# A change to a kernel

A Trainium2 kernel in raw Bass. Each change is traced through the code before it is run; then its result is given, and at the end why.

## The inputs

From the reference program:

~~~python
D_MODEL = 1024
BATCH = 1
SEQ = 512
DEPTH = 1
DEC_BATCH = 1
DEC_SEQ = 32
PAST_LEN = 256
CHUNK = 64
REC_BLOCK = CHUNK // 4
HG_HEADS = 4
HG_DK = 128
HG_DV = 128
GDN_HEADS = 4
GDN_DK = 128
GDN_DV = 128
CONV_W = 4
D_FF = -(-(8 * D_MODEL) // (3 * 256)) * 256
N_MOD = 6
EPS = 1e-6
HG_QK = HG_HEADS * HG_DK
HG_V = HG_HEADS * HG_DV
GDN_QK = GDN_HEADS * GDN_DK
GDN_V = GDN_HEADS * GDN_DV
CONV_CH = 2 * GDN_QK + GDN_V
IN_SIZES = (HG_QK, HG_QK, HG_V, HG_V, GDN_QK, GDN_QK, GDN_V, GDN_HEADS, GDN_HEADS, GDN_V, D_MODEL, D_MODEL)
D_IN = 2 * HG_QK + 2 * HG_V + 2 * GDN_QK + 2 * GDN_V + 2 * GDN_HEADS + 2 * D_MODEL
kernel_name = "hybrid_hgrn2_gdn_streaming_step"
_drawn_inputs = setup_inputs
def setup_inputs(seed: int = 0) -> dict:
    key = jax.random.key(seed)
    ks = jax.random.split(key, 24)
    nrm = lambda k, shape, scale: jax.random.normal(k, shape, jnp.float32) * scale
    dt = jnp.exp(jax.random.uniform(ks[15], (DEPTH, GDN_HEADS), jnp.float32, math.log(1e-3), math.log(1e-1)))
    return {
        "x_prompt": nrm(ks[0], (BATCH, SEQ, D_MODEL), 1.0),
        "x_sample": nrm(ks[1], (DEC_BATCH, DEC_SEQ, D_MODEL), 1.0),
        "state_hgrn": nrm(ks[2], (DEPTH, DEC_BATCH, HG_HEADS, HG_DK, HG_DV), 0.5),
        "state_gdn": nrm(ks[3], (DEPTH, DEC_BATCH, GDN_HEADS, GDN_DK, GDN_DV), 0.1),
        "state_conv": nrm(ks[4], (DEPTH, DEC_BATCH, CONV_W - 1, CONV_CH), 1.0),
        "c_prompt": nrm(ks[5], (BATCH, D_MODEL), 1.0),
        "c_sample": nrm(ks[6], (DEC_BATCH, D_MODEL), 1.0),
        "w_ada": nrm(ks[7], (DEPTH, D_MODEL, N_MOD * D_MODEL), 0.5 * D_MODEL ** -0.5),
        "b_ada": nrm(ks[8], (DEPTH, N_MOD * D_MODEL), 0.02),
        "norm_mix": 1.0 + nrm(ks[9], (DEPTH, D_MODEL), 0.02),
        "w_in": nrm(ks[10], (DEPTH, D_MODEL, D_IN), D_MODEL ** -0.5),
        "hg_lb": nrm(ks[11], (DEPTH, HG_QK), 1.0),
        "hg_norm": 1.0 + nrm(ks[12], (DEPTH, HG_DV), 0.02),
        "conv_w": nrm(ks[13], (DEPTH, CONV_W, CONV_CH), CONV_W ** -0.5),
        "gdn_a_log": jnp.log(jax.random.uniform(ks[14], (DEPTH, GDN_HEADS), jnp.float32, 1.0, 16.0)),
        "gdn_dt_bias": dt + jnp.log(-jnp.expm1(-dt)),
        "gdn_norm": 1.0 + nrm(ks[16], (DEPTH, GDN_DV), 0.02),
        "w_proj_a": nrm(ks[17], (DEPTH, HG_V, D_MODEL), HG_V ** -0.5),
        "w_proj_b": nrm(ks[18], (DEPTH, GDN_V, D_MODEL), GDN_V ** -0.5),
        "w_out": nrm(ks[19], (DEPTH, D_MODEL, D_MODEL), D_MODEL ** -0.5),
        "norm_ffn": 1.0 + nrm(ks[20], (DEPTH, D_MODEL), 0.02),
        "w_up": nrm(ks[21], (DEPTH, D_MODEL, 2 * D_FF), D_MODEL ** -0.5),
        "w_down": nrm(ks[22], (DEPTH, D_FF, D_MODEL), D_FF ** -0.5),
        "final_norm": 1.0 + nrm(ks[23], (D_MODEL,), 0.02),
    }
def setup_inputs(seed=0):
    import zlib
    import numpy as np
    out = dict(_drawn_inputs(seed))
    spreads = {}
    factors = {'state_hgrn': 4.965, 'hg_norm': 8.0, 'gdn_norm': 8.0, 'norm_ffn': 8.0, 'final_norm': 2.903}
    for name, (base, spread) in spreads.items():
        noise = np.random.default_rng([zlib.crc32(name.encode()), seed]).standard_normal(out[name].shape)
        drawn = base * np.exp(spread * noise) if base else spread * noise
        out[name] = jnp.asarray(drawn.astype(out[name].dtype))
    for name, factor in factors.items():
        out[name] = (out[name] * factor).astype(out[name].dtype)
    return out
~~~

## The kernel

This version passes the check below. Parts that the changes do not touch are left out, as marked.

~~~python
from contextlib import ExitStack
import numpy as np
import concourse.bass as bass
from concourse import mybir
F32 = mybir.dt.float32
F32R = mybir.dt.float32r
U32 = mybir.dt.uint32
ALU = mybir.AluOpType
ACT = mybir.ActivationFunctionType
P = 128
D = 1024
KD = D // P
SEQ, DEC = 512, 32
TOK = SEQ + DEC
HALF = TOK // 2
NH = 4
CONV_W = 4
D_FF = 2816
KF = D_FF // P
QUAD = 32
# ... lines 21 to 23 left out
N_CHUNK = SEQ // P
CHUNKS = N_CHUNK + 1
FILLS = [(0, 1), (2, 3), (4,)]
QSCALE = float(P) ** -0.5
EARLY = 4
THIRDS = [range(0, 3), range(3, 6), range(6, KD)]
# ... lines 30 to 45 stand in the diff
BETWEEN = [
    (('g_x', 0, 0), 1), (('g_y', 0, 2), 1), (('g_y', 0, 4), 4), (('g_y', 0, 6), 2), (('g_u', 0, 0), 3),
# ... lines 48 to 67 left out
ROW = TOK + 8
# ... lines 69 to 76 left out
    def __init__(self, w, nk, src, k0, group, first, last, m=P, cols=None):
        self.w, self.nk, self.src, self.k0, self.group = w, nk, src, k0, group
        self.first, self.last, self.m, self.cols = first, last, m, cols or m
def make_plan(t):
    jobs, groups, plan, quicks = [], [], [], []
    def tile(w, c0, m=P):
        return w[:, c0:c0 + m].rearrange("(k p) m -> p k m", p=P)
    def add(kind, arg, parts):
        g = len(groups)
        for n, part in enumerate(parts):
# ... lines 87 to 92 left out
        add(kind, arg, [dict(w=tile(t["w_in"], c0), nk=KD, src="h", k0=0)])
    def do(name, *arg):
        plan.append((name, *arg))
# ... lines 96 to 142 left out
        left = list(parts)
# ... lines 144 to 159 left out
        plan.extend(s for s in steps if s[0] not in ("job", "half"))
# ... lines 161 to 188 left out
    gagb = lambda: add("gagb", 0, [dict(w=t["w_in"][:, 3584:3584 + 2 * NH].rearrange("(k p) m -> p k m", p=P),
                                         nk=KD, src="h", k0=0, m=QUAD + NH, cols=2 * NH)])
# ... lines 191 to 250 left out
    for k, m, inside, after in (("b", EARLY - 1, O_ORDER[0:1], O_ORDER[1:3]), ("a", EARLY, O_ORDER[3:4], O_ORDER[4:6]),
                                ("b", EARLY, O_ORDER[6:7], O_ORDER[7:8])):
# ... lines 253 to 266 left out
    for m in range(KD):
        add("out", m, [dict(w=tile(t["w_out"], m * P), nk=KD, src="y", k0=0)])
    plan.insert(len(plan) - 1, ("split", len(jobs) + 1))
# ... lines 270 to 275 stand in the diff
        for c0 in (0, D_FF):
# ... lines 277 to 285 stand in the diff
            nxt = u + 1 if u < us[-1] else None
            for p in range(len(PRODUCTS)):
                do("q_mul", u, p)
            if u > us[0]:
                do("q_a", u - 1, 0)
                do("q_hi", u, "d")
# ... lines 292 to 322 left out
            if nxt is not None:
                do("q_hi", nxt, 3)
                do("q_lo", nxt, 3)
            do("q_silu", u, 0)
        do("q_a", us[-1], 0)
        do("q_ahi", us[-1])
        do("q_alo", us[-1])
# ... lines 330 to 352 stand in the diff
        add("down", m, [dict(w=t["w_down"][k0 * P:(k0 + nk) * P, m * P:(m + 1) * P].rearrange("(k p) m -> p k m", p=P),
                             nk=nk, src="a", k0=k0) for k0, nk in ((PART, KD), (PART + KD, KF - PART - KD))])
# ... lines 355 to 360 left out
        plan.extend(s for s in steps if s[0] == "job")
# ... lines 362 to 371 left out
        while plan[at][0] not in stops:
# ... lines 373 to 393 left out
        if plan[n][0] in ("g_norm", "onorm"):
# ... lines 395 to 406 left out
    for before, count in BETWEEN:
        at = next(i for i, x in enumerate(plan) if key(x) == before)
# ... lines 409 to 430 left out
def build(nc, t, outs):
    jobs, groups, plan, quicks = make_plan(t)
# ... lines 433 to 441 left out
    for kind, _, _ in groups:
# ... lines 443 to 445 left out
    split = [i for i in range(len(jobs)) if i not in quick_at]
# ... lines 447 to 451 left out
    ending = len(groups) - 1
# ... lines 453 to 460 left out
    order = [nth(n) for n in range(len(plan))]
# ... lines 462 to 466 left out
    with ctx:
        def sb(name, shape, dt=F32):
            return ctx.enter_context(nc.sbuf_tensor(name, shape, dt))
        def sem(name):
            return ctx.enter_context(nc.semaphore(name))
# ... lines 472 to 479 left out
        mod = sb("mod", [P, 6 * KD, 2])
        gain = sb("gain", [P, 2, KD])
# ... lines 482 to 488 left out
        h_hi = sb("h_hi", [P, KD, ROW], F32R)
        h_lo = sb("h_lo", [P, KD, ROW], F32R)
# ... lines 491 to 495 left out
        val = sb("val", [P, 2, TOK])
        base = (nc.sbuf_base + 31) // 32 * 32
        room = 229344 - base
        where = dict(rec=base, mix=base, ffn=base)
        def at(phase, name, shape, dt=F32, off=None):
            if off is None:
                off = where[phase]
                where[phase] = off + (int(np.prod(shape[1:])) * 4 + 31) // 32 * 32
                assert where[phase] <= base + room, (phase, name, where[phase] - base, room)
            return nc.alloc_sbuf_tensor_at(name, shape, dt, offset=off)
        row, tile = TOK * 4, CHUNKS * 2 * P * 4
        xT = at("rec", "xT", [P, KD, TOK])
# ... lines 508 to 580 left out
        where["mix"] += 2 * KD * row
        o_hi = at("mix", "o_hi", [P, 2 * NH, TOK], F32R)
        o_lo = at("mix", "o_lo", [P, 2 * NH, TOK], F32R)
        gate = at("mix", "gate", [P, 2, TOK])
        ya = at("mix", "ya", [P, 2, TOK])
# ... lines 586 to 591 stand in the diff
        x7_lo = at("ffn", "x7_lo", [P, 7, KP, HALF], F32R)
        x7 = at("ffn", "x7", [P, 7, KP, HALF], off=x7_at + 7 * KP * HALF * 4)
        ytok = at("ffn", "ytok", [P, CHUNKS, D], off=x7_at)
        sum_hi = at("ffn", "sum_hi", [P, 4, KP, P], F32R)
        sum_lo = at("ffn", "sum_lo", [P, 4, KP, P], F32R)
# ... lines 597 to 603 left out
        b12 = at("ffn", "b12", [P, KP, HALF], off=near + 2 * 2 * row)
        w_aside["ffn"] = (at("ffn", "up0_hi", [P, KD, P], F32R, off=near + 3 * 2 * row),
                          at("ffn", "up0_lo", [P, KD, P], F32R, off=near + 3 * 2 * row + KD * P * 4))
        ff_shift = at("ffn", "ff_shift", [P, 2, 2, 2])
        g_act = sq
        partial = nc.alloc_sbuf_tensor_at("partial", [P, 4, HALF], F32, offset=rn_at)
        def a_tile(m):
            j = m if m < PART else m - PART
            return a_near[:, j, :, :] if j < 5 else a_far[:, j - 5, :, :]
# ... lines 613 to 616 left out
        src = dict(h=(h_hi, h_lo), o=(o_hi, o_lo), y=(y_hi, y_lo), h2=(h_hi, h_lo))
# ... lines 618 to 628 left out
        G = ctx.enter_context(nc.psum_tensor("G", [P, 2, 2, 512], F32))
# ... lines 630 to 658 left out
        silu_done = sem("silu_done")
        rn_ready = sem("rn_ready")
        rn_used = sem("rn_used")
        val_ready = sem("val_ready")
        hi_ready = sem("hi_ready")
        lo_ready = sem("lo_ready")
# ... lines 665 to 693 left out
        x_scaled = sem("x_scaled")
        x_shifted = sem("x_shifted")
        x_summed = sem("x_summed")
        x7_hi_done = sem("x7_hi_done")
        x7_lo_done = sem("x7_lo_done")
        sum_ready = dict(pool=sem("sum_ready_pool"), dve=sem("sum_ready_dve"))
        q_hi_done = sem("q_hi_done")
        q_lo_done = sem("q_lo_done")
        q_done = sem("q_done")
        q_kept = sem("q_kept")
        q_out = sem("q_out")
# ... lines 705 to 718 left out
        def bc(ap, n):
            return ap.unsqueeze(len(ap.shape)).broadcast_to([*ap.shape, n])
# ... lines 721 to 727 stand in the diff
            who, k = freed[n]
            eng.wait_ge(bank_user[who], k)
        def wait_slot(eng, g):
            who, k = slot_freed[g]
            eng.wait_ge(slot_user[who], k)
# ... lines 733 to 738 left out
        GROUPS = [slice(0, SEQ), slice(SEQ, TOK)]
# ... lines 740 to 748 left out
        def spot(*step):
            return plan.index(step)
# ... lines 751 to 767 left out
        groups_at = {(kind, arg): g for g, (kind, arg, _) in enumerate(groups)}
# ... lines 769 to 776 left out
            return pair if name[0] == "g" else 2 + pair
        run_first = {}
# ... lines 779 to 798 stand in the diff
            eng.wait_ge(sum_ready[who], len(own) * u + own.index(what) + 1)
        def sum_of(u, what):
# ... lines 801 to 803 left out
        def a_no(u):
            return 4 * KD + quicks[u][1]
# ... lines 806 to 809 left out
        def _(sp):
# ... lines 811 to 814 left out
            def load(i):
                if i - RAW in quick_at:
                    u, h = quick_at[i - RAW]
                    sp.wait_ge(q_lo_done, 6 * u + 5 + h)
# ... lines 819 to 849 left out
        for i, job in enumerate(jobs):
# ... lines 851 to 935 left out
        def _(act):
            steps = [0]
            pend = []
            seen = dict(conv=0, og=0, val=0)
# ... lines 940 to 948 left out
            def split_weights(i):
# ... lines 950 to 959 left out
                    act.wait_ge(job_done, i - 2)
                elif nth_ring[i] >= 2:
# ... lines 962 to 972 stand in the diff
                dst = pend.pop()
                act.wait_ge(cy_ready, seen["conv"])
                loaded[0] = "silu"
                act.activation(dst[:, 0:SEQ], cy[:, 0:SEQ], ACT.Silu)
                act.activation(dst[:, SEQ:TOK], cy[:, SMP:SMP + DEC], ACT.Silu).then_inc(conv_ready, 1)
            def rnorm(n, count):
                q, bank = norms[n], first_fill[n]
                dst = rn[:, q % 2, :]
                ln_exp_tables()
                if q >= 2:
                    act.wait_ge(rn_used, q - 1)
                for k, cols_ in enumerate(GROUPS):
                    act.wait_ge(fill_done, bank + k + 1)
                    act.activation(dst[:, cols_], R[:, (bank + k) % 4, 0:cols_.stop - cols_.start], ACT.Ln,
                                   bias=eps[:, 0:1], scale=1.0 / count).then_inc(bank_user["act"], 1)
                wait_bank(act, bank + 1)
                act.activation(dst, dst, ACT.Exp, scale=-0.5).then_inc(rn_ready, 1)
            def read_banks(n, k0, pieces, func=ACT.Copy, scale=1.0):
                for k, (dst, view) in enumerate(pieces):
                    act.wait_ge(fill_done, first_fill[n] + k0 + k + 1)
# ... lines 993 to 1006 left out
            for n, step in enumerate(plan):
                name, a = step[0], step[1:]
# ... lines 1009 to 1028 stand in the diff
                    hi = quick_weights(u, what)[0]
                    if what == "g":
                        wait_weights(act, i)
                        act.wait_ge(job_done, ring[nth_ring[i] - 2] + 1)
                        act.activation(hi, raw[:, i % RAW, :, :], ACT.Copy).then_inc(q_hi_done, 1)
                    elif what == "d":
# ... lines 1035 to 1037 left out
                        act.activation(hi, raw_block(u, 2, 2), ACT.Copy).then_inc(q_hi_done, 1)
                    else:
                        wait_sum(act, u, what)
                        act.activation(hi, w_sum[:, what - 1, :, :], ACT.Copy).then_inc(q_hi_done, 1)
                elif name == "q_read":
                    u, r = a
                    act.wait_ge(q_done, 7 * u + READS[r] + 1)
# ... lines 1045 to 1051 stand in the diff
                    act.wait_ge(q_out, 3 * u + (3, 1)[h])
                    loaded[0] = "silu"
                    x = q_halves(g_act[:, u % 2, :])[h]
                    act.activation(x, x, ACT.Silu).then_inc(q_silu_done, 1)
                elif name == "q_ahi":
                    v = a_no(a[0])
                    act.wait_ge(val_ready, v + 1)
                    act.activation(a_tile(quicks[a[0]][1])[:, 0, :], val[:, v % 2, :], ACT.Copy).then_inc(hi_ready, 1)
# ... lines 1060 to 1104 left out
                elif name == "h1":
                    act.wait_ge(gain_ready, a[0] + 1)
                    for k in (2 * a[0], 2 * a[0] + 1):
                        seen["val"] += 1
                        for g, cols_ in enumerate(GROUPS):
                            ins = act.activation(h_hi[:, k, cols_], xT[:, k, cols_], ACT.Identity,
                                                 bias=mod[:, k, g:g + 1], scale=gain[:, g, k:k + 1])
# ... lines 1112 to 1180 left out
                elif name == "tail":
# ... lines 1182 to 1194 left out
                    cols_ = slice((KD - 1) * P, D)
# ... lines 1196 to 1210 left out
                elif name == "evac":
                    g = a[0]
                    kind, arg, _ = groups[g]
# ... lines 1214 to 1240 left out
                    elif kind in ("hi", "hq"):
                        pair, h = arg
                        wait_group(act, g)
                        dst = inp[:, pair, h, :]
# ... lines 1245 to 1253 left out
                    elif kind == "og":
                        if arg == NH:
                            act.wait_ge(cy_ready, 12)
                        elif arg == 0:
                            wait_bank(act, last_bank[spot("g_o", 1, 3)])
# ... lines 1259 to 1262 left out
                    elif kind == "gate":
                        k, m = (0, 1)[arg[0] == "b"], arg[1]
                        if m == 0:
                            wait_bank(act, last_bank[spot("g_o", 1, 3)])
# ... lines 1267 to 1269 left out
                        elif m > EARLY:
                            wait_slot(act, groups_at[("pa", "pb")[k], m - 1])
                        wait_group(act, g)
                        loaded[0] = "sigmoid"
                        act.activation(halves(gate_row(k, m)), slot_view(g), ACT.Sigmoid)\
                            .then_inc(slot_user["act"], 1)
                    elif kind == "pa":
                        if arg == 0:
# ... lines 1278 to 1284 stand in the diff
                        for grp, cols_ in enumerate(GROUPS):
# ... lines 1286 to 1296 stand in the diff
            later = []
            seen = dict(val=0, conv=0, u=0, s=0)
# ... lines 1299 to 1304 left out
            def split_weights(i):
                job = jobs[i]
                dve.wait_ge(w_hi_done, nth_split[i] + 1)
                if i == gab:
                    hi, lo = weights(i)
                    for q in range(2):
                        at_ = slice(q * QUAD, q * QUAD + NH)
                        ins = dve.tensor_tensor(lo[:, :, at_], raw[:, i % RAW, :, q * NH:(q + 1) * NH],
                                                hi[:, :, at_].bitcast(F32), ALU.subtract)
                    ins.then_inc(w_lo_done, 1)
                    return
                hi, lo = (w[:, 0:job.nk, 0:job.m] for w in weights(i))
                dve.tensor_tensor(lo, raw[:, i % RAW, 0:job.nk, 0:job.m], hi.bitcast(F32),
# ... lines 1318 to 1340 stand in the diff
            def bank(n, k):
                dve.wait_ge(fill_done, first_fill[n] + k + 1)
                return (first_fill[n] + k) % 4
            def copy_packed(n, dst, mask, lv):
# ... lines 1345 to 1366 left out
            for n, step in enumerate(plan):
                name, a = step[0], step[1:]
                if name in ("job", "duo", "split_next"):
                    if a[-1] == out0:
                        low_parts()
                    if follows.get(a[-1]) not in (None, *early) and (name == "split_next" or a[-1] not in woven):
# ... lines 1373 to 1401 stand in the diff
                    u, what = a
                    i = quicks[u][0]
# ... lines 1404 to 1409 left out
                    dve.tensor_tensor(w_sum[:, what - 1, :, :], *sum_of(u, what), ALU.add).then_inc(sum_ready["dve"], 1)
                elif name == "q_lo":
# ... lines 1412 to 1418 stand in the diff
                    dve.tensor_tensor(lo, x, hi.bitcast(F32), ALU.subtract).then_inc(q_lo_done, 1)
                elif name == "q_c12":
                    u = a[0]
                    low_parts()
                    dve.wait_ge(q_done, 7 * u + 4)
                    dve.wait_ge(q_kept, 4 * u + 3)
                    dve.tensor_tensor(q_halves(g_act[:, u % 2, :])[1], q_bank(u, "y"), partial[:, 2, :], ALU.add)\
                        .then_inc(q_out, 1)
                elif name == "q_c22":
                    u = a[0]
                    dve.wait_ge(q_kept, 4 * u + 4)
                    dve.tensor_tensor(q_halves(val[:, a_no(u) % 2, :])[1], partial[:, 3, :], partial[:, 1, :], ALU.add)\
                        .then_inc(q_out, 1)
                elif name == "q_c11":
                    u = a[0]
                    dve.wait_ge(q_done, 7 * u + 6)
                    dve.tensor_tensor(q_halves(g_act[:, u % 2, :])[0], q_bank(u, "z"), partial[:, 0, :], ALU.add)\
                        .then_inc(q_out, 1)
                elif name == "q_a":
# ... lines 1438 to 1440 left out
                    if h:
                        dve.wait_ge(q_out, 3 * u + 2)
# ... lines 1443 to 1446 left out
                elif name == "q_alo":
                    v = a_no(a[0])
                    hi, lo = (a_tile(quicks[a[0]][1])[:, part, :] for part in range(2))
# ... lines 1450 to 1497 left out
                elif name == "ada_part":
                    u, g = a
                    half = u // ADA_TILES
# ... lines 1501 to 1662 left out
                elif name in ("g_o", "h_o"):
# ... lines 1664 to 1674 left out
                    for h in range(2):
# ... lines 1676 to 1678 left out
                        else:
                            last = (c + 1) * P - 1 if c < N_CHUNK else TOK - 1
# ... lines 1681 to 1715 left out
                elif name == "o_sq":
                    hd = a[0]
                    wait_bank(dve, last_bank[spot("h_o" if hd < NH else "g_o", hd % NH // 2, 3)])
# ... lines 1719 to 1724 left out
                elif name == "ogate":
# ... lines 1726 to 1730 left out
                    wait_slot(dve, groups_at["og", hd])
                    dve.tensor_tensor(x, o[:, hd, :], og_row(hd), ALU.mult).then_inc(val_ready, 1)
                    low_parts(1)
                elif name == "last":
                    if a[0] == 0:
                        dve.wait_ge(half_done, 1)
                    else:
                        wait_group(dve, ending)
                    whole, spans = LAST[a[0]]
                    m = KD - 1
                    for grp, span in enumerate(spans):
                        start = span.start - whole.start
                        ins = dve.scalar_tensor_tensor(xT[:, m, span], G[:, ending % 2, a[0], start:start + span.stop - span.start],
                                                       mod[:, 5 * KD + m, grp:grp + 1], xT[:, m, span], ALU.mult, ALU.add)
                    link(ins)
                    span = whole
                    dve.tensor_tensor(sq[:, 0, span], xT[:, m, span], xT[:, m, span], ALU.mult).then_inc(acc_ready, 1)
                    if a[0] == 0:
                        dve.wait_ge(fill_done, last_bank[spot("y_t", m - 2)] + 1)
                    dve.tensor_scalar(val[:, m % 2, span], xT[:, m, span],
                                      vT[:, NA + VB["final"] + m:NA + VB["final"] + m + 1], None,
                                      ALU.mult).then_inc(yT_ready, 1)
                elif name == "tail":
                    dve.wait_ge(tok_rn, a[0] + 1)
                    wait_bank(dve, last_bank[spot("y_t", KD - 2)])
                    for c in TAIL[a[0]][::2]:
                        L = length(c)
                        dve.tensor_scalar(ytok[0:L, c, 0:D - P], ytok[0:L, c, 0:D - P], rn_tok[0:L, 2 * c:2 * c + 1], None,
                                          ALU.mult).then_inc(y_scaled["dve"], 1)
# ... lines 1760 to 1766 stand in the diff
                        dve.wait_ge(sp_log, 1)
                        dve.tensor_scalar(vec4[:, 3:4], vec4[:, 2:3], -1.0, None, ALU.mult)
                        ga = acc[0:NH, :]
                        dve.tensor_scalar(rows[:, 0, :], ga, vec4[:, 0:1], 0.0, ALU.add, ALU.max)
                        link(dve.tensor_scalar(rows[:, 1, :], ga, vec4[:, 0:1], None, ALU.add))
                        dve.scalar_tensor_tensor(rows[:, 1, :], rows[:, 0, :], -2.0, rows[:, 1, :], ALU.mult,
                                                 ALU.add).then_inc(x_rows, 1)
                    elif kind in ("pa", "pb"):
                        wait_group(dve, g)
                        k = 0 if kind == "pa" else 1
                        wait_slot(dve, groups_at["gate", ("ab"[k], arg)])
# ... lines 1778 to 1782 left out
                        if kind == "pa":
                            x = new_val(y_hi[:, arg, :], y_lo[:, arg, :])
                            dve.tensor_tensor(x, ya[:, 0, :], ya[:, 1, :], ALU.add).then_inc(val_ready, 1)
                    elif g != ending and kind in ("out", "down", "down_a"):
# ... lines 1787 to 1790 left out
                        for grp, half, inside, cols_ in PIECES:
                            ins = dve.scalar_tensor_tensor(xT[:, arg, cols_], G[:, s, half, inside],
                                                           mod[:, v * KD + arg, grp:grp + 1], xT[:, arg, cols_],
                                                           ALU.mult, ALU.add)
# ... lines 1795 to 1801 stand in the diff
                            ins.then_inc(val_ready, 1)
                        if kind != "down_a":
                            add_square(arg, 1 if kind == "out" else 2)
                        if kind == "out" and arg == KD - 1:
                            low_parts()
                        if kind == "down":
                            if arg >= 2:
                                dve.wait_ge(fill_done, last_bank[spot("y_t", arg - 2)] + 1)
# ... lines 1810 to 1812 left out
                    elif kind == "ffg":
                        if arg == 0:
                            mean_rn = rnorm(spot("sums"))
                        wait_group(dve, g)
                        dve.tensor_tensor(halves(g_act[:, arg % 2, :]), slot_view(g), halves(mean_rn), ALU.mult)
# ... lines 1818 to 1832 stand in the diff
            def fill(n, k, products):
                f = first_fill[n] + k
# ... lines 1835 to 1839 left out
            def products(*parts, ks=None):
                for k in range(jobs[parts[0][0]].nk) if ks is None else ks:
                    for i, half in parts:
                        job = jobs[i]
# ... lines 1844 to 1850 stand in the diff
                            pe.wait_ge(lo_ready, need)
                            seen["lo"] = need
                        wh, wl = (w[:, k, 0:job.m] for w in weights(i))
                        xh, xl = moving(job, k, cols_)
# ... lines 1855 to 1875 left out
            def wait_lv(pair, lv):
                wait_bank(pe, last_bank[spot("g_y", pair, lv)])
            pe.wait_ge(ident_in, 16)
            for n, step in enumerate(plan):
                name, a = step[0], step[1:]
                if name == "job":
                    i = a[0]
                    job = jobs[i]
# ... lines 1884 to 1896 stand in the diff
                    else:
                        products((a[0], 1), ks=THIRDS[0] if a[0] in woven else None)
                elif name == "more":
                    products((a[0], a[1]), ks=THIRDS[a[2]])
                elif name == "q_mul":
                    u, p = a
                    first = run_first[u]
                    what, b = PRODUCTS[p]
                    bank = "xyxyxzx"[p]
                    if p == 0:
                        if u < first + 2:
                            wait_slot(pe, groups_before[first] - 2 + u - first)
                        else:
                            pe.wait_ge(val_ready, a_no(u - 2) + 1)
                    elif p == 1 and u > first:
                        pe.wait_ge(q_out, 3 * (u - 1) + 1)
                    elif p == 5:
                        if u == first:
                            wait_slot(pe, groups_before[first] - 1)
                        else:
# ... lines 1917 to 1925 stand in the diff
                    out = q_bank(u, bank)
                    for k in range(KP):
                        wh, wl = hi[:, k, :], lo[:, k, :]
# ... lines 1929 to 1940 left out
                elif name == "first_chunks":
                    wait_slot(pe, jobs[a[0]].group - 2)
# ... lines 1943 to 2169 left out
    low = np.stack([m[0:QUAD, 0:QUAD].T for m in levels[:LAST_SMALL + 1]], 1)
    low = np.tile(low, (P // QUAD, 1, 1)).astype(np.float32)
# ... lines 2172 to 2177 left out
    row = lambda *names: np.concatenate([x[n].reshape(-1, P) for n in names])
# ... lines 2179 to 2208 left out
~~~

## The check

Each version is built for the chip and then run in the instruction-level simulator with its race detector on. The run must end, and the outputs must be finite and agree with the reference within bounds. A version can fail by a data race, a semaphore race, a deadlock, NaN or inf, wrong values, a read of memory that it has not written, or a refusal by the build. The simulator fills memory that was never written with NaN and refuses most reads of bytes that still belong to an earlier tile. The race detector takes semaphore waits and drains, with what follows from them, as order. Queue order serves between TensorE's matmuls and transposes, except in the row-tile case below; on another engine it does not order a compute instruction's write after an earlier compute instruction's read, whatever the distance. It also counts as data races, when nothing orders them, two engines on one PSUM bank and 32-partition quadrant, reads included; two matmuls from different row tiles of one tiling mode into one bank and quadrant; and two Pool instructions in which different Q7 cores both read or both write the same 16 partitions, the cores being counted from each operand's start partition. A wait on an engine's compute instruction covers its earlier compute instructions. Most reads of SBUF or PSUM bytes last written under another tensor's name are refused, padding included.

## Change 1, to the kernel above

~~~diff
--- before.py
+++ after.py
@@ -30,16 +30,22 @@
 PACK = 2 * N_CHUNK
 LAST_SMALL = 4
 STAGES = 4
-PLAIN = 4
+PLAIN = 5
 PART = 10
 KP = KD // 2
 SUM_BY = {1: "pool", 2: "dve", 4: "dve", 3: "pool"}
 SUM_ORDER = (1, 2, 4, 3)
-PRODUCTS = (("g", 0), (1, 1), (2, 2), (4, 3), (3, 4), ("g", 5), ("d", 6))
 SUM_USED = {1: 2, 2: 3, 4: 4, 3: 5}
 READS = (0, 1, 2, 4)
 PREPARED = ("g", 1, 2, 4, 3, "d")
-B11, NT1, NT2, B22, T3, B21, T4 = range(7)
+FIRST_HI = (1, 2, "g", 4, 3, "d")
+FIRST_LO = (1, "g", 2, 4, 3, "d")
+T4, B11, NT1, NT2, B22, T3, B21 = range(7)
+B12 = 7
+NORMED = (B11, B12, B22, B21)
+SUMMED = (NT1, NT2, T3, T4)
+ROUNDED = (B11, NT1, B22, NT2, T3, B21, T4)
+PRODUCTS = (("g", B11), (1, NT1), (2, NT2), (4, B22), (3, T3), ("g", B21), ("d", T4))
 SUMS_AT = 4
 ADA_TILES = 4 * KD
 HK = D // 2
@@ -270,6 +276,7 @@
     def up(m):
         add("ffg", m, [dict(w=tile(t["w_up"], m * P), nk=KD, src="h2", k0=0)])
         add("ffu", m, [dict(w=tile(t["w_up"], D_FF + m * P), nk=KD, src="h2", k0=0)])
+        do("up_mul", m)
     def quick(m):
         u = len(quicks)
         quicks.append((len(jobs), m))
@@ -277,9 +284,9 @@
             jobs.append(Job(tile(t["w_up"], c0 + m * P), KD, "x7", 0, None, True, True))
         return u
     def prepare(u):
-        return [("q_add", u, 1), ("q_add", u, 2), ("q_hi", u, "g"), ("q_hi", u, 1), ("q_lo", u, "g"), ("q_hi", u, 2),
-                ("q_lo", u, 1), ("q_add", u, 4), ("q_hi", u, 4), ("q_lo", u, 2), ("q_add", u, 3), ("q_lo", u, 4),
-                ("q_hi", u, 3), ("q_lo", u, 3), ("q_hi", u, "d"), ("q_lo", u, "d")]
+        return [("q_add", u, 1), ("q_add", u, 2), ("q_hi", u, 1), ("q_lo", u, 1), ("q_hi", u, 2), ("q_add", u, 4)], \
+               [("q_hi", u, "g"), ("q_lo", u, "g"), ("q_lo", u, 2), ("q_hi", u, 4), ("q_add", u, 3)], \
+               [("q_lo", u, 4), ("q_hi", u, 3), ("q_lo", u, 3), ("q_hi", u, "d"), ("q_lo", u, "d")]
     def quick_run(ms):
         us = [quick(m) for m in ms]
         for u in us:
@@ -330,23 +337,39 @@
     def behind_step(step, *steps):
         at = plan.index(step) + 1
         plan[at:at] = steps
+    u0 = len(jobs)
     for n in range(2):
-        do("first_chunks", len(jobs) + n)
+        do("first_chunks", u0 + n)
+    do("split", u0 + 2)
     do("sums")
-    u0 = len(jobs)
+    for b in NORMED[:3]:
+        do("x_norm", b)
+    do("x_shift", B11)
     duo(lambda: up(0))
     for m in range(1, PLAIN):
         up(m)
-    behind_step(("duo", u0, u0 + 1), *[("x_norm", k) for k in (0, 2, 4, 6, 1, 3, 5, 7)])
-    behind_step(("half", u0 + 2), *[("x_sum", j) for j in (NT1, NT2, T3, T4)])
-    for i, blocks in ((3, (B11, NT1)), (4, (NT2,)), (5, (B22, T3)), (6, (B21, T4))):
-        behind_step(("half", u0 + i), *[(x, b) for b in blocks for x in ("x_hi", "x_lo")])
-    behind_step(("half", u0 + 7), *prepare(0))
+    first, last = u0 + 2, u0 + 2 * PLAIN - 1
+    later_mul = ("up_mul", 0)
+    plan.remove(later_mul)
+    behind_step(("duo", u0, u0 + 1), ("split_hi", first + 1))
+    behind_step(("half", first), ("split_lo", first + 1), ("x_norm", B21), ("x_shift", B12), later_mul)
+    behind_step(("half", first + 1), ("x_sum", NT1), ("x_hi", B11), ("x_shift", B22), ("x_lo", B11))
+    behind_step(("half", first + 2), ("x_sum", NT2), ("x_shift", B21), ("x_hi", NT1))
+    behind_step(("half", first + 3), ("x_sum", T3), ("x_lo", NT1), ("x_hi", B22), ("x_sum", T4), ("x_hi", NT2))
+    behind_step(("half", first + 4), ("x_lo", B22), ("x_hi", T3))
+    behind_step(("half", first + 5), ("x_lo", NT2), ("x_hi", B21), ("x_lo", T3))
+    behind_step(("half", first + 6), ("x_hi", T4), ("x_lo", B21))
+    sums, high, low = prepare(0)
+    behind_step(("half", last), ("x_lo", T4), *sums, *high)
+    plan.extend(low)
     quick_run(range(PLAIN, PART))
     for m in range(KD):
         add("down_a", m, [dict(w=t["w_down"][k0 * P:(k0 + nk) * P, m * P:(m + 1) * P].rearrange("(k p) m -> p k m", p=P),
-                               nk=nk, src="a", k0=k0) for k0, nk in ((0, PART - KD), (PART - KD, KD))])
-    behind_step(("half", len(jobs) - 2), *prepare(len(quicks)))
+                               nk=nk, src="a", k0=k0) for k0, nk in ((0, PART // 2), (PART // 2, PART // 2))])
+    sums, high, low = prepare(len(quicks))
+    behind_step(("half", len(jobs) - 2), *sums)
+    behind_step(("half", len(jobs) - 1), *high)
+    plan.extend(low)
     quick_run(range(PART, KF))
     for m in range(KD):
         mark = len(plan)
@@ -586,6 +609,7 @@
         assert where["mix"] == base + 36 * row
         y_hi = at("mix", "y_hi", [P, KD, TOK], F32R)
         y_lo = at("mix", "y_lo", [P, KD, TOK], F32R, off=base + KD * row)
+        xg = at("ffn", "xg", [P, KD, TOK], off=base + 2 * KD * row)
         where["ffn"] += KD * row
         x7_at = where["ffn"]
         x7_hi = at("ffn", "x7_hi", [P, 7, KP, HALF], F32R)
@@ -721,7 +745,7 @@
         def mid(ap, n):
             return ap.unsqueeze(1).broadcast_to([ap.shape[0], n, ap.shape[1]])
         def slot_view(g):
-            return G[:, g % 2, :, 0:HALF]
+            return G[:, slot_of(g), :, 0:HALF]
         def halves(ap):
             return ap.rearrange("p (n t) -> p n t", n=2)
         def wait_bank(eng, n):
@@ -779,20 +803,22 @@
         for u, (i, m) in enumerate(quicks):
             run_first[u] = u if not u or quicks[u - 1][0] + 2 != i else run_first[u - 1]
         groups_before = {u: sum(x[0] == "evac" for x in plan[:plan.index(("q_mul", u, 0))]) for u in run_first.values()}
-        run_ends = {groups_before[f]: max(u for u in run_first if run_first[u] == f) for f in groups_before}
+        run_last = {f: max(u for u in run_first if run_first[u] == f) for f in groups_before}
+        def slot_of(g):
+            return (g + sum(groups_before[f] <= g and (run_last[f] - f + 1) % 2 for f in groups_before)) % 2
+        def run_before(g):
+            return next((f for f in groups_before if g - groups_before[f] in (0, 1)), None)
         def q_bank(u, which):
             first = run_first[u]
-            s = groups_before[first] % 2
+            s = slot_of(groups_before[first] - 2)
             if which == "x":
                 return G[:, (s + u - first) % 2, 0, 0:HALF]
             return G[:, s if which == "y" else 1 - s, 1, 0:HALF]
         def raw_block(u, i, j):
             at_ = (quicks[u][0] + i - 1) % RAW
             return raw[:, at_, j - 1:KD:2, :]
-        def x_places(k):
-            if k % 2:
-                return x7[:, B21, k // 2, :], x7[:, B22, k // 2, :]
-            return x7[:, B11, k // 2, :], b12[:, k // 2, :]
+        def x_block(b):
+            return b12[:, :, :] if b == B12 else x7[:, b, :, :]
         def wait_sum(eng, u, what):
             who = SUM_BY[what]
             own = [s for s in SUM_ORDER if SUM_BY[s] == who]
@@ -962,11 +988,11 @@
                     act.wait_ge(job_done, ring[nth_ring[i] - 2] + 1)
                 act.activation(weights(i)[0][:, 0:job.nk, 0:job.m], raw[:, i % RAW, 0:job.nk, 0:job.m],
                                ACT.Copy).then_inc(w_hi_done, 1)
-            def split_val(dst):
+            def split_val(dst, src=None):
                 v = seen["val"]
                 seen["val"] += 1
                 act.wait_ge(val_ready, v + 1)
-                act.activation(dst, val[:, v % 2, :], ACT.Copy).then_inc(hi_ready, 1)
+                act.activation(dst, val[:, v % 2, :] if src is None else src, ACT.Copy).then_inc(hi_ready, 1)
             def conv_silu():
                 if not pend:
                     return
@@ -1009,20 +1035,27 @@
                 if name in ("job", "duo", "split_next"):
                     if follows.get(a[-1]) not in (None, *early) and (name == "split_next" or a[-1] not in woven):
                         split_weights(follows[a[-1]])
-                elif name == "x_norm":
-                    k = a[0]
-                    act.wait_ge(x_scaled, order[n] + 1)
-                    left, right = x_places(k)
-                    for dst, g in ((left, 0), (right[:, 0:SEQ - HALF], 0), (right[:, SEQ - HALF:HALF], 1)):
-                        ins = act.activation(dst, dst, ACT.Identity, bias=mod[:, 3 * KD + k, g:g + 1])
+                elif name == "x_shift":
+                    b = a[0]
+                    act.wait_ge(x_scaled, NORMED.index(b) + 1)
+                    x = x_block(b)
+                    for j in range(KP):
+                        k = 2 * j + (b in (B21, B22))
+                        for g, cols_ in ((0, slice(0, SEQ - HALF)), (1, slice(SEQ - HALF, HALF))) \
+                                if b in (B12, B22) else ((0, slice(0, HALF)),):
+                            ins = act.activation(x[:, j, cols_], x[:, j, cols_], ACT.Identity, bias=mod[:, 3 * KD + k, g:g + 1])
                     ins.then_inc(x_shifted, 1)
                 elif name == "x_hi":
                     b = a[0]
-                    if b in (NT1, NT2, T3, T4):
-                        act.wait_ge(x_summed, (NT1, NT2, T3, T4).index(b) + 1)
+                    if b in SUMMED:
+                        act.wait_ge(x_summed, SUMMED.index(b) + 1)
                     else:
-                        act.wait_ge(x_shifted, KD)
+                        act.wait_ge(x_shifted, NORMED.index(b) + 1)
+                    if b not in (T4, B11, NT1, NT2):
+                        act.wait_ge(x_scaled, len(NORMED))
                     act.activation(x7_hi[:, b, :, :], x7[:, b, :, :], ACT.Copy).then_inc(x7_hi_done, 1)
+                elif name == "up_mul":
+                    split_val(a_tile(a[0])[:, 0, :])
                 elif name == "q_hi":
                     u, what = a
                     i = quicks[u][0]
@@ -1045,7 +1078,7 @@
                     if u:
                         act.wait_ge(q_out, 3 * (u - 1) + (3, 2, 1, 2)[r])
                     else:
-                        act.wait_ge(val_ready, a_no(0))
+                        wait_slot(act, groups_before[0] - 1)
                     act.activation(partial[:, r, :], q_bank(u, "y" if r == 1 else "x"), ACT.Copy).then_inc(q_kept, 1)
                 elif name == "q_silu":
                     u, h = a
@@ -1278,7 +1311,7 @@
                             act.wait_ge(state_out, 32 * len(units))
                         split_val(y_hi[:, arg, :])
                     elif kind == "out":
-                        split_val(h_hi[:, arg, 0:TOK])
+                        split_val(h_hi[:, arg, 0:TOK], xg[:, arg, :])
                     elif kind == "ffg":
                         wait_slot(act, g)
                         loaded[0] = "silu"
@@ -1286,11 +1319,6 @@
                             x = g_act[:, arg % 2, cols_]
                             ins = act.activation(x, x, ACT.Silu, bias=ff_shift[:, 0, arg % 2, grp:grp + 1])
                         ins.then_inc(silu_done, 1)
-                    elif kind == "ffu":
-                        v = seen["val"]
-                        seen["val"] += 1
-                        act.wait_ge(val_ready, v + 1)
-                        act.activation(a_tile(arg)[:, 0, :], val[:, v % 2, :], ACT.Copy).then_inc(hi_ready, 1)
         @block.vector
         def _(dve):
             steps = [0]
@@ -1318,23 +1346,23 @@
                                   ALU.subtract).then_inc(w_lo_done, 1)
             def low_parts(keep=0):
                 while len(later) > keep:
-                    v, hi, lo, shift = later.pop(0)
+                    v, hi, lo, shift, x = later.pop(0)
                     dve.wait_ge(hi_ready, v + 1)
                     if shift is None:
-                        ins = dve.tensor_tensor(lo, val[:, v % 2, :], hi.bitcast(F32), ALU.subtract)
+                        ins = dve.tensor_tensor(lo, x, hi.bitcast(F32), ALU.subtract)
                     else:
                         for g, cols_ in enumerate(GROUPS):
                             ins = dve.scalar_tensor_tensor(lo[:, cols_], val[:, v % 2, cols_], shift[:, g:g + 1],
                                                            hi[:, cols_].bitcast(F32), ALU.add, ALU.subtract)
                     ins.then_inc(lo_ready, 1)
-            def new_val(hi, lo, shift=None):
+            def new_val(hi, lo, shift=None, x=None):
                 v = seen["val"]
                 seen["val"] += 1
                 low_parts(1)
                 if v >= 2:
                     dve.wait_ge(lo_ready, v - 1)
-                later.append((v, hi, lo, shift))
-                return val[:, v % 2, :]
+                later.append((v, hi, lo, shift, val[:, v % 2, :] if x is None else x))
+                return later[-1][-1]
             def rnorm(n):
                 dve.wait_ge(rn_ready, norms[n] + 1)
                 return rn[:, norms[n] % 2, :]
@@ -1373,29 +1401,23 @@
                         split_weights(follows[a[-1]])
                     low_parts()
                 elif name == "x_norm":
-                    k = a[0]
-                    mean_rn = rnorm(spot("sums"))
-                    left, right = x_places(k)
-                    for dst, g, cols_ in ((left, 0, slice(0, HALF)), (right[:, 0:SEQ - HALF], 0, slice(HALF, SEQ)),
-                                          (right[:, SEQ - HALF:HALF], 1, slice(SEQ, TOK))):
-                        ins = dve.scalar_tensor_tensor(dst, xT[:, k, cols_], gain[:, g, k:k + 1], mean_rn[:, cols_],
-                                                       ALU.mult, ALU.mult)
-                    ins.then_inc(x_scaled, 1)
+                    b = a[0]
+                    cols_ = slice(HALF, TOK) if b in (B12, B22) else slice(0, HALF)
+                    dve.tensor_tensor(x_block(b), xg[:, int(b in (B21, B22)):KD:2, cols_],
+                                      mid(rnorm(spot("sums"))[:, cols_], KP), ALU.mult).then_inc(x_scaled, 1)
                 elif name == "x_sum":
                     j = a[0]
-                    dve.wait_ge(x_shifted, KP if j == NT1 else KD)
-                    if j == NT1:
-                        ins = dve.tensor_tensor(x7[:, j, :, :], x7[:, B11, :, :], b12[:, :, :], ALU.subtract)
-                    elif j == T3:
-                        ins = dve.tensor_tensor(x7[:, j, :, :], x7[:, B22, :, :], b12[:, :, :], ALU.subtract)
+                    dve.wait_ge(x_shifted, (2, 3, 3, 4)[SUMMED.index(j)])
+                    if j in (NT1, T3):
+                        ins = dve.tensor_tensor(x_block(j), x_block(B11 if j == NT1 else B22), x_block(B12), ALU.subtract)
                     else:
                         dve.wait_ge(x_summed, 1 if j == NT2 else 2)
-                        ins = dve.scalar_tensor_tensor(x7[:, j, :, :], x7[:, NT1 if j == NT2 else NT2, :, :], -1.0,
-                                                       x7[:, B22 if j == NT2 else B21, :, :], ALU.mult, ALU.subtract)
+                        ins = dve.scalar_tensor_tensor(x_block(j), x_block(NT1 if j == NT2 else NT2), -1.0,
+                                                       x_block(B22 if j == NT2 else B21), ALU.mult, ALU.subtract)
                     ins.then_inc(x_summed, 1)
                 elif name == "x_lo":
                     b = a[0]
-                    dve.wait_ge(x7_hi_done, b + 1)
+                    dve.wait_ge(x7_hi_done, ROUNDED.index(b) + 1)
                     dve.tensor_tensor(x7_lo[:, b, :, :], x7[:, b, :, :], x7_hi[:, b, :, :].bitcast(F32), ALU.subtract)\
                         .then_inc(x7_lo_done, 1)
                 elif name == "q_add" and SUM_BY[a[1]] == "dve":
@@ -1412,7 +1434,7 @@
                     u, what = a
                     i = quicks[u][0]
                     hi, lo = quick_weights(u, what)
-                    dve.wait_ge(q_hi_done, 6 * u + PREPARED.index(what) + 1)
+                    dve.wait_ge(q_hi_done, 6 * u + (FIRST_HI if run_first[u] == u else PREPARED).index(what) + 1)
                     if what in (1, 2):
                         wait_sum(dve, u, 2 * what)
                     x = raw[:, i % RAW, :, :] if what == "g" else raw_block(u, 2, 2) if what == "d" else w_sum[:, what - 1, :, :]
@@ -1760,7 +1782,7 @@
                 elif name == "evac":
                     g = a[0]
                     kind, arg, _ = groups[g]
-                    s = g % 2
+                    s = slot_of(g)
                     done = slot_user["dve"]
                     if kind == "gagb":
                         wait_slot(dve, g)
@@ -1795,7 +1817,7 @@
                         ins.then_inc(done, 1)
                         wait_slot(dve, g)
                         if kind == "out":
-                            x = new_val(h_hi[:, arg, 0:TOK], h_lo[:, arg, 0:TOK])
+                            x = new_val(h_hi[:, arg, 0:TOK], h_lo[:, arg, 0:TOK], x=xg[:, arg, :])
                             for grp, cols_ in enumerate(GROUPS):
                                 ins = dve.tensor_scalar(x[:, cols_], xT[:, arg, cols_], gain[:, grp, arg:arg + 1], None,
                                                         ALU.mult)
@@ -1818,15 +1840,23 @@
                         dve.tensor_copy(ff_shift[:, 0, arg % 2, :], G[:, s, 1, HALF:HALF + 2]).then_inc(done, 1)
                     elif kind == "ffu":
                         wait_group(dve, g)
-                        x = new_val(*(a_tile(arg)[:, part, :] for part in range(2)))
-                        dve.tensor_tensor(halves(x), slot_view(g), halves(mean_rn), ALU.mult)
+                        v = seen["val"]
+                        seen["val"] += 1
+                        low_parts()
+                        dve.wait_ge(lo_ready, v - 1)
+                        dve.tensor_tensor(halves(val[:, v % 2, :]), slot_view(g), halves(mean_rn), ALU.mult)
                         dve.tensor_copy(ff_shift[:, 1, arg % 2, :], G[:, s, 1, HALF:HALF + 2]).then_inc(done, 1)
-                        wait_slot(dve, g)
-                        dve.wait_ge(silu_done, arg + 1)
-                        for grp, cols_ in enumerate(GROUPS):
-                            ins = dve.scalar_tensor_tensor(x[:, cols_], x[:, cols_], ff_shift[:, 1, arg % 2, grp:grp + 1],
-                                                           g_act[:, arg % 2, cols_], ALU.add, ALU.mult)
-                        ins.then_inc(val_ready, 1)
+                elif name == "up_mul":
+                    m = a[0]
+                    v = seen["val"] - 1
+                    x = val[:, v % 2, :]
+                    wait_slot(dve, groups_at["ffu", m])
+                    dve.wait_ge(silu_done, m + 1)
+                    for grp, cols_ in enumerate(GROUPS):
+                        ins = dve.scalar_tensor_tensor(x[:, cols_], x[:, cols_], ff_shift[:, 1, m % 2, grp:grp + 1],
+                                                       g_act[:, m % 2, cols_], ALU.add, ALU.mult)
+                    ins.then_inc(val_ready, 1)
+                    later.append((v, *(a_tile(m)[:, part, :] for part in range(2)), None, x))
         @block.tensor
         def _(pe):
             seen = dict(s=0, lo=0)
@@ -1844,7 +1874,7 @@
                         cols_ = slice(HALF, TOK + 2 if job.src == "h2" else TOK) if half else slice(0, HALF)
                         if job.group == ending:
                             cols_ = LAST[half][0]
-                        out = G[0:job.m, job.group % 2, half, 0:cols_.stop - cols_.start]
+                        out = G[0:job.m, slot_of(job.group), half, 0:cols_.stop - cols_.start]
                         at = job.k0 + k
                         need = vals_before[job.src] + (O_ORDER.index(at) if job.src == "o" else at) + 1
                         if need > seen["lo"]:
@@ -1884,13 +1914,19 @@
                     g = job.group
                     if job.first and g >= 2:
                         wait_slot(pe, g - 2)
-                        if g in run_ends:
-                            pe.wait_ge(q_out, 3 * run_ends[g] + 1)
-                        elif g - 1 in run_ends:
-                            pe.wait_ge(val_ready, a_no(run_ends[g - 1]) + 1)
+                        first = run_before(g)
+                        if first is not None:
+                            u = run_last[first]
+                            same = slot_of(groups_before[first] - 2 + u - first) == slot_of(g)
+                            pe.wait_ge(val_ready, a_no(u if same else u - 1) + 1)
                     pe.wait_ge(w_lo_done, nth_split[i] + 1)
                     products((i, 0), ks=range(KD - 1) if i == out0 else THIRDS[0] if i in woven else None)
                 elif name == "half":
+                    g = jobs[a[0]].group
+                    if jobs[a[0]].first and run_before(g) is not None:
+                        first = run_before(g)
+                        same = slot_of(groups_before[first] - 2) == slot_of(g)
+                        pe.wait_ge(q_out, 3 * run_last[first] + (1 if same else 3))
                     if a[0] == out0:
                         products((a[0], 1), ks=range(KD - 1))
                         products((a[0], 0), (a[0], 1), ks=(KD - 1,))
@@ -1917,9 +1953,9 @@
                             pe.wait_ge(q_out, 3 * u)
                     if p in (2, 3, 4, 6):
                         pe.wait_ge(q_kept, 4 * u + {2: 1, 3: 2, 4: 3, 6: 4}[p])
-                    pe.wait_ge(q_lo_done, 6 * u + PREPARED.index(what) + 1)
+                    pe.wait_ge(q_lo_done, 6 * u + (FIRST_LO if first == u else PREPARED).index(what) + 1)
                     if u == 0:
-                        pe.wait_ge(x7_lo_done, b + 1)
+                        pe.wait_ge(x7_lo_done, ROUNDED.index(b) + 1)
                     hi, lo = quick_weights(u, what)
                     if what == "g":
                         hi, lo = (w[:, p // 5:KD:2, :] for w in (hi, lo))
~~~

### Trace

1. Hunks in order.
- Constants: `PLAIN` 4→5; the x7 blocks are renumbered (T4=0, B11=1, NT1=2, NT2=3, B22=4, T3=5, B21=6); new `B12`, `NORMED`, `SUMMED`, `ROUNDED`, `FIRST_HI`, `FIRST_LO`.
- Plan: `up_mul` becomes its own step, `prepare` returns three lists, and the x steps are spread behind the halves; the `down_a` split is 5+5.
- Memory: new `xg` [P, KD, TOK] at `base + 2 * KD * row`.
- PSUM: `slot_of` and `q_bank` choose G slots.
- ScalarE: `x_norm` becomes `x_shift` per block; `x_hi` waits change; `split_val` takes a source.
- VectorE: `later` carries x; `x_norm` reads xg; `x_sum` and `x_lo` counts change; ffu evac is split.
- TensorE: slot waits in `job` and `half`, plus the q counts.

2. Layout in rows of 2176 bytes. xT takes rows 0..8 and `x7_at` is row 8. One block is 4·272·4 = 4352 bytes, 2 rows. x7_hi takes rows 8..22 (30464 bytes, a multiple of 32), so x7_lo starts at row 22. x7 has `off=x7_at + 7 * KP * HALF * 4`, which is also row 22. So x7[b] and x7_lo[b] are the same bytes, rows 22+2b..24+2b, and `x_lo` writes in place over its source.

3. xg takes rows 16..24. Does it meet live data? From `where["mix"] += 2 * KD * row`, o_hi takes rows 16..24. Its matmul readers precede the out matmuls in TensorE order, and the out evac follows `wait_group`. xg meets x7_hi blocks 4, 5, 6 (rows 16..22) and x7 block 0 (rows 22..24, T4). For the x7_hi blocks, `if b not in (T4, B11, NT1, NT2)` makes ScalarE wait for `x_scaled` 4, after every xg read by `x_norm`. VectorE had already waited on `hi_ready` for ScalarE's own xg reads, through `low_parts()` at out `arg == KD - 1`. These writes are ordered.

4. `x_sum` T4 writes over xg k=6 and 7. It waits for `x_shifted` 4; the fourth shift waits for `x_scaled` 4, so all four `x_norm` reads are complete. This closes as well.

5. Counts. The `x_norm` order is B11, B12, B22, then B21 behind half(first). The `x_shift` order is B11, B12, B22, B21, so `NORMED.index(b) + 1` fits. Sums NT1, NT2, T3, T4 need shifts 2, 3, 3, 4, as the tuple gives. The `x_hi` order is B11, NT1, B22, NT2, T3, B21, T4, which equals ROUNDED. The x_lo order is B11, NT1, B22, NT2, T3, B21, T4, the same. For T4, the wait on `x7_hi_done` is 7.

6. q counts for u=0. `prepare(0)` gives hi 1, 2, g, 4, 3, d = FIRST_HI and lo 1, g, 2, 4, 3, d = FIRST_LO. Product 0 waits for lo g at count 2, which also covers lo 1. The counts agree.

7. In-place write against x7 readers: is the last `x_sum` that reads x7[b] complete before `x_lo` b writes? The pairs:
- B11: read by NT1.
- NT1: read by NT2.
- B22: read by T3 and NT2.
- NT2: read by T4.
- B21: read by T4.

Program order is right in all five. Completion needs more, because VectorE queue order does not order a write after an earlier read here.

8. B11 is the tightest. The plan has `behind_step(("half", first + 1), ("x_sum", NT1), ("x_hi", B11), ("x_shift", B22), ("x_lo", B11))`. On VectorE only `x_sum` NT1 and `x_lo` B11 remain, back to back.
- `x_sum` NT1: waits `x_shifted` 2, reads x7[1] (rows 24..26) and b12, writes x7[2], increments `x_summed` to 1.
- `x_lo` B11: waits `x7_hi_done` 1, reads x7[1], writes x7_lo[1], rows 24..26.

9. Could the wait on `x7_hi_done` 1 carry NT1's completion? Its producer is ScalarE's `x_hi` B11. That step takes the else branch, `x_shifted` ≥ NORMED.index(B11)+1 = 1, and B11 is exempt from the `x_scaled` wait. ScalarE's earlier x waits are on `x_scaled` 1 and 2, raised by `x_norm`, before NT1. No ScalarE step between NT1 and `x_hi` B11 waits on `x_summed`. ScalarE can therefore raise `x7_hi_done` before NT1 has even started.

10. Could VectorE wait on itself in between? The first self-wait on `x_summed` is in `x_sum` NT2, `dve.wait_ge(x_summed, 1 if j == NT2 else 2)`, behind half(first+2), after `x_lo` B11. An evac with `wait_slot(dve, g)` would cover NT1, but the steps are inserted contiguously after the half, so any evac comes before NT1 or after `x_lo` B11. Later plan passes are partly left out; no printed line puts a waiting step between the two.

11. Contrast with the removed form: all four sums stood behind half(u0+2), and NT2's wait on `x_summed` 1 confirmed NT1 before `x_lo` B11 at half(u0+3). The move took away exactly that order. The Trainium skill's VectorE page also warns that the DRAIN is only a start-to-start gap, not a data-visibility fence; the detector accepts waits and drains, and neither separates this pair.

12. Other pairs. `x_lo` NT1 (first+3) follows NT2 (first+2), with the evac of the job between, whose `wait_slot(dve, g)` covers NT2. `x_lo` B22 (first+4) follows T3 (first+3), again across an evac. `x_lo` NT2 and B21 follow T4 by two halves or more. Only B11 shares one insertion with its reader.

13. ffu/`up_mul`: ffu writes val[v%2] after `low_parts()` and `lo_ready` v-1. `up_mul` rewrites it in place after `wait_slot` on its own evac and `silu_done` m+1, then appends to `later`. ScalarE's `split_val` waits for `val_ready`. For m=0, `up_mul` needs evac ffu0 before half(first); the `duo` placement is left out and no fault is claimed.

14. G slots: the first run has 5 quicks (5..9), odd, so slot parity flips for groups from `groups_before` on. `job` waits for `val_ready` of the last or last-but-one quick and `half` waits for `q_out` of the y or z bank. The parity comes from one function on all engines, and nothing there contradicts it.

15. Weighing: the one pair found is VectorE's `x_sum` NT1 reading x7[:, B11] and VectorE's `x_lo` B11 writing the same bytes as x7_lo. It is unordered on every schedule, since no wait path exists. Values would probably come out right, as the engine streams in order. The forecast is a data race report on those bytes.

Verdict before the run: it fails with a data race (chance of passing: 17 in 100).

### Result

The version read memory that it had not written, or went out of bounds.

~~~text
RuntimeError: Attempt to read data for psum tensor G (id: 1) accessed memory that's partially uninitialized
~~~

## Trying a fix

The message says that an instruction read columns of PSUM tensor `G` that hold no written data; it names no instruction or columns. The change picks slots with `slot_of`. Its first quick run has `PART - PLAIN` = 5 members, odd; the second has `KF - PART` = 12, even. So `slot_of(ending)` is `(ending + 1) % 2`. TensorE writes the ending group there, over `LAST[half][0]`, but VectorE's step `last` still reads `G[:, ending % 2, ...]`. Before the change the run lengths were 6 and 12, and both agreed. `LAST` is left out; likely a span exceeds the at most 274 columns that ordinary jobs write, so the other slot has unwritten columns. The reader must follow the writer's function; undoing the flip would break the quick banks. No other printed read of `G` keeps the plain parity.

~~~diff
--- before.py
+++ after.py
@@ -1763,5 +1763,5 @@
                     for grp, span in enumerate(spans):
                         start = span.start - whole.start
-                        ins = dve.scalar_tensor_tensor(xT[:, m, span], G[:, ending % 2, a[0], start:start + span.stop - span.start],
+                        ins = dve.scalar_tensor_tensor(xT[:, m, span], G[:, slot_of(ending), a[0], start:start + span.stop - span.start],
                                                        mod[:, 5 * KD + m, grp:grp + 1], xT[:, m, span], ALU.mult, ALU.add)
                     link(ins)
~~~

Both halves of `last` now read the slot that the ending group's matmuls write, behind the same `half_done` and group waits. No count or space changes. The remaining risk is the pair of the first forecast: `x_lo` of B11 overwrites bytes that `x_sum` NT1 reads, with no printed wait between them, and left-out lines may place or omit one. That keeps the forecast moderate. Chance of passing: 62 in 100.

The patched version passed the check.

The pass confirms that reading `slot_of(ending)` in `last` cures the fault; it adds no wait and gives up nothing of the change. The try guessed at the left-out `LAST` widths, which the run does not show, and the patched version was not run on a chip. The try's remark that undoing the flip would break the quick banks is not borne out by the printed code: `q_bank` and the waits in `job` and `half` all go through `slot_of`, so with plain parity in that function they would still agree. Such a fix would instead have taken back the change's choice of slots.

## Why change 1 failed

The rule, from the code alone: a reader of G must name the slot that the writing matmul wrote, and a formula of its own serves only while it gives the same slot. Before the change both sides of `last` used `% 2`, which protected it. The waits there order it behind the ending group but do not pick the slot. A chip would be harmed (not run): the code makes `last` scale and add another group's leftovers into xT's last block.

The trace in hindsight. Step 14 went wrong: "The parity comes from one function on all engines". It assumed that every user of G's slots had been converted, and no step visited VectorE's `last`. A search for every `% 2` index into G, set beside the step's own finding that five quicks flip the parity, would have shown it. Step 14 also did not evaluate `same = slot_of(groups_before[first] - 2 + u - first) == slot_of(g)`. For the last of the five quicks that argument crosses the flip, so the two following groups' waits are swapped. The first group then waits for the last quick and the second only for the last but one; TensorE meets the longer wait first, so nothing is left uncovered.

Steps 8 to 11 and 15 called the `x_sum` NT1 read and the `x_lo` B11 write a race "on every schedule". The byte overlap is correct, and the printed lines name no wait between them. But the patched version keeps both steps unchanged and passed with the race detector on, so the forecast data race report on that pair did not come. Step 10 had noted that later plan passes are partly left out, yet step 15 concluded that "no wait path exists". Step 12 also rests on a wait that is not there: after the change the `ffg` and `ffu` branches of VectorE's `evac` hold no `wait_slot(dve, g)`, and the one that `ffu` had now stands in `up_mul`. No printed wait orders the B11 pair, and the simulator's pass does not settle that pair on a chip.

To carry over. When a change replaces a slot formula such as `g % 2` with a function, list every read and write of that PSUM tensor, the special last-group branches included, and evaluate both formulas for a group after the parity flips.
